# A change to a kernel

A Trainium2 kernel in raw Bass. Each change is traced through the code before it is run; then its result is given, and at the end why.

## The inputs

From the reference program:

~~~python
D_MODEL = 1024
BATCH = 1
SEQ = 512
DEPTH = 2
CTX_LEN = 256
GRID_W = 64
BLOCK = 128
WINDOW = 128
ROPE_BASE = 10000.0
EPS = 1e-6
N_MOD = 6
D_FF = 4 * D_MODEL
A_HEADS = 4
A_HEAD_DIM = D_MODEL // 8
A_WIDTH = A_HEADS * A_HEAD_DIM
A_GATES = 4 * A_HEADS
B_HEADS = 8
B_KV_HEADS = 2
B_HEAD_DIM = D_MODEL // 16
B_WIDTH = B_HEADS * B_HEAD_DIM
B_KV_WIDTH = B_KV_HEADS * B_HEAD_DIM
AB_IN = 4 * A_WIDTH + A_GATES + B_WIDTH + 2 * B_KV_WIDTH
AB_OUT = A_WIDTH + B_WIDTH
C_HEADS = 8
C_KV_HEADS = 2
C_HEAD_DIM = D_MODEL // 8
C_WIDTH = C_HEADS * C_HEAD_DIM
C_KV_WIDTH = C_KV_HEADS * C_HEAD_DIM
C_IN = C_WIDTH + 2 * C_KV_WIDTH
D_MIX = D_MODEL
HEAD_DIM = 64
A_WIDTH_2 = A_HEADS * HEAD_DIM
A_CHUNK = 128
B_DK = 64
B_DV = 64
B_WIDTH_2 = B_HEADS * B_DV
B_CONV = 4
B_CHUNK = 64
C_HEADS_2 = 4
C_DK = 32
C_DV = 64
C_KEY = C_HEADS_2 * C_DK
C_WIDTH_2 = C_HEADS_2 * C_DV
C_RANK = 16
C_TAU = 16.0
C_CHUNK = 64
D_FF_2 = 2816
ALPHA = (2.0 * DEPTH) ** 0.25
EPS_2 = 1e-5
def setup_inputs(seed=0):
    out = dict(first_inputs(seed))
    for name, value in second_inputs(seed + 1).items():
        if name != "x":
            out[name + "_2"] = value
    return out
def setup_inputs(seed=0):
    import zlib
    import numpy as np
    out = dict(_drawn_inputs(seed))
    spreads = {}
    factors = {'norm1_g': 3.129,
     'mlstm_norm_g': 8.0,
     'swa_q_norm_g': 8.0,
     'swa_k_norm_g': 8.0,
     'swa_sink': 8.0,
     'c_q_norm_g': 8.0,
     'c_k_norm_g': 8.0,
     'sgu_ln_g_2': 8.0,
     'sgu_ln_b_2': 57.543,
     'sgu_b_2': 3.502,
     'gdn_norm_g_2': 2.838,
     'gla_gate_b_2': 8.0,
     'gla_norm_g_2': 5.131}
    for name, (base, spread) in spreads.items():
        noise = np.random.default_rng([zlib.crc32(name.encode()), seed]).standard_normal(out[name].shape)
        drawn = base * np.exp(spread * noise) if base else spread * noise
        out[name] = __import__('jax').numpy.asarray(drawn.astype(out[name].dtype))
    for name, factor in factors.items():
        out[name] = (out[name] * factor).astype(out[name].dtype)
    return out
~~~

## The kernel

This version passes the check below. Parts that the changes do not touch are left out, as marked.

~~~python
from contextlib import ExitStack
import numpy as np
import concourse.bass as bass
from concourse import mybir
F32 = mybir.dt.float32
F32R = mybir.dt.float32r
ALU = mybir.AluOpType
ACT = mybir.ActivationFunctionType
AX = mybir.AxisListType.X
P = 128
D = 1024
KD = D // P
CTX = 256
SEQ = 512
TOK = CTX + SEQ
NT = TOK // P
NCT = CTX // P
NLT = SEQ // P
# ... lines 19 to 42 left out
SECOND = [("m_ge", 128), ("sel", 1024), ("selp", 512), ("m_gla", 128), ("bd_gla", 256),
# ... lines 44 to 46 left out
    for name, cols in names:
# ... lines 48 to 51 left out
FIRST_AT, N_FIRST = offsets(FIRST)
SECOND_AT, N_SECOND = offsets(SECOND)
# ... lines 54 to 86 left out
def ftiles(w, cols, kt=KD):
# ... lines 88 to 102 left out
def ttiles(w, cols, kt=KD):
# ... lines 104 to 132 left out
        self.sem = sem
# ... lines 134 to 138 left out
    def next(self, who, step=1):
        self.seen[who] = self.seen.get(who, 0) + step
        return self.seen[who]
# ... lines 142 to 147 left out
        self.first = 0
# ... lines 149 to 155 left out
def program(nc, xT_d, vec_d, shared_d, first_d, second_d, gup_d, sguw_d, sgub_d, crow_d, ada_d, w_d, out_d):
    with ExitStack() as ctx:
        def sb(name, cols):
            return ctx.enter_context(nc.sbuf_tensor(name, [P, cols], F32))
        def signal(name):
            return Signal(ctx.enter_context(nc.semaphore(name)))
# ... lines 162 to 165 left out
        XH = ctx.enter_context(nc.sbuf_tensor("XH", [P, 2 * KD, TOK], F32))
        X, H = XH[:, 0:KD, :], XH[:, KD:2 * KD, :]
# ... lines 168 to 174 left out
        con2 = sb("con2", max(N_FIRST, N_SECOND))
        mods = ctx.enter_context(nc.sbuf_tensor("mods", [P, 2, 2, 48], F32))
        amul = ctx.enter_context(nc.sbuf_tensor("amul", [P, 2, 2, 2, 8], F32))
        cs = ctx.enter_context(nc.sbuf_tensor("cs", [P, 8, 2], F32))
        small = sb("small", 160)
        PS = ctx.enter_context(nc.psum_tensor("PS", [P, 8, 512], F32))
        def V(name, i=0, n=1):
            return vec[:, VOFF[name][0] + i:VOFF[name][0] + i + n]
        def C(name, i=0, n=P):
            if name in SHARED_AT:
                return con[:, SHARED_AT[name] + i:SHARED_AT[name] + i + n]
            at = FIRST_AT[name] if name in FIRST_AT else SECOND_AT[name]
            return con2[:, at + i:at + i + n]
        def area(at, *dims, of=arena):
            n = int(np.prod(dims))
            assert at + n <= ARENA, (at, n)
            a = of[:, at:at + n]
            if len(dims) == 2:
                return a.rearrange("p (a b) -> p a b", a=dims[0])
            if len(dims) == 3:
                return a.rearrange("p (a b c) -> p a b c", a=dims[0], b=dims[1])
            return a
# ... lines 197 to 200 left out
        small_loaded = signal("sgu_loaded")
# ... lines 202 to 210 left out
        dve_step = signal("dve_step")
# ... lines 212 to 225 left out
        def a_link(act, ins):
            ins.then_inc(act_step.sem, 1)
            act.wait_ge(act_step.sem, act_step.next("act"))
        def v_link(dve, ins):
            ins.then_inc(dve_step.sem, 1)
            dve.wait_ge(dve_step.sem, dve_step.next("dve"))
# ... lines 232 to 502 left out
        def split_dve(src, second, segs):
            def fn(dve):
                for k in range(KD):
                    for lo, hi in segs:
                        split_input(dve, src, second, k, lo, hi)
                    split_ahead(dve, k, 3)
            return fn
        def copy_act(dst, scale=1.0):
# ... lines 511 to 523 left out
        scratch = sb("scratch", 512)
        diags = scratch
        rstd = sb("rstd", 512)
        mean = sb("mean", 512)
        ada_extra = sb("ada_extra", 512)
        silu_ctx = sb("silu_ctx", D)
# ... lines 530 to 606 left out
        def modulate(l, n):
            def affine(act, k, lo, hi):
                for s, a, b in streams(lo, hi):
                    ins = nc.scalar.activation(H[:, k, a:b], H[:, k, a:b], ACT.Identity,
                                               bias=mods[:, l, s, 24 * n + k:24 * n + k + 1], scale=amul[:, l, s, n, k:k + 1])
                return ins
            return affine
        def layer_norm_affine(name, l):
            def affine(act, k, lo, hi):
                return nc.scalar.activation(X[:, k, lo:hi], H[:, k, lo:hi], ACT.Identity, bias=V(name + "_b", 8 * l + k),
                                            scale=V(name + "_g", 8 * l + k))
# ... lines 618 to 665 left out
        def head_norm(items, at):
            sq = [area(at + 512 * i, 512) for i in range(HSQ)]
            rs = [area(at + 512 * (HSQ + i), 512) for i in range(HRS)]
            per = -(-len(items) // -(-len(items) // HRS))
            def width(it):
                return it[0].shape[-1]
            def act_fn(act):
                for g in range(0, len(items), per):
                    group = range(g, min(g + per, len(items)))
                    for i in group:
                        if i >= HSQ:
                            act.wait_ge(hn_sum.sem, hn_sum.at("act", i - HSQ))
                        nc.scalar.activation(sq[i % HSQ][:, 0:width(items[i])], items[i][0], ACT.Square).then_inc(hn_sq.sem, 1)
                    for i in group:
                        act.wait_ge(hn_sum.sem, hn_sum.at("act", i))
                        if i >= HRS:
                            act.wait_ge(hn_done.sem, hn_done.at("act", i - HRS))
                        it = items[i]
                        ins = nc.scalar.activation(rs[i % HRS][:, 0:width(it)], PS[:, i % 8, 0:width(it)], ACT.Ln, bias=V(it[4]), scale=it[3])
                    a_link(act, ins)
                    for i in group:
                        r = rs[i % HRS][:, 0:width(items[i])]
                        nc.scalar.activation(r, r, ACT.Exp, scale=-0.5).then_inc(hn_std.sem, 1)
                hn_sum.advance("act", len(items))
                hn_done.advance("act", len(items))
            def pe_fn(pe):
                for i, it in enumerate(items):
                    pe.wait_ge(hn_sq.sem, hn_sq.at("pe", i))
                    if i >= 8:
                        pe.wait_ge(hn_std.sem, hn_std.at("pe", i - 8))
                    pe.matmul(PS[:, i % 8, 0:width(it)], C(it[2]), sq[i % HSQ][:, 0:width(it)], start=True, stop=True).then_inc(hn_sum.sem, 1)
                hn_sq.advance("pe", len(items))
                hn_std.advance("pe", len(items))
            def dve_fn(dve):
                for i, (src, dst, _, _, _, gain, extra) in enumerate(items):
                    r = rs[i % HRS][:, 0:src.shape[-1]]
                    dve.wait_ge(hn_std.sem, hn_std.at("dve", i))
                    ins = nc.vector.scalar_tensor_tensor(out=dst, in0=src, scalar=gain, in1=r, op0=ALU.mult, op1=ALU.mult)
                    if extra is not None:
                        v_link(dve, ins)
                        ins = nc.vector.tensor_tensor(dst, dst, extra, ALU.mult)
                    ins.then_inc(hn_done.sem, 1)
                hn_std.advance("dve", len(items))
            return pe_fn, act_fn, dve_fn
# ... lines 710 to 731 left out
        def attention(groups, scale, p_at, pt_at, by_diagonal):
# ... lines 733 to 779 left out
                                ins = pe.transpose(turned_ps, p_tile, C("ident"))
# ... lines 781 to 810 left out
                            nc.vector.tensor_scalar(diag(u), C("ident"), col(u, 5), None, ALU.mult).then_inc(at_n.sem, 1)
# ... lines 812 to 817 left out
            def act_fn(act):
                for i in range(n + 4):
# ... lines 820 to 828 left out
                    if 2 <= i < n + 2:
# ... lines 830 to 837 left out
                        nc.scalar.activation(turned[gi % 2][:, 0:kt, j * P:j * P + P], src, ACT.Copy).then_inc(at_tc.sem, 1)
# ... lines 839 to 878 left out
        def split_hidden(h_hi, h, h_lo):
            def post(dve, o, lo, hi):
                dve.wait_ge(evac[o.who].sem, o.freed)
                v_link(dve, high_part(h_hi(lo, hi), h(lo, hi)))
                nc.vector.tensor_tensor(h_lo(lo, hi), h(lo, hi), h_hi(lo, hi).bitcast(F32), ALU.subtract).then_inc(hidden_ready.sem, 1)
# ... lines 884 to 929 left out
        def gates_act(act):
# ... lines 931 to 934 left out
            nc.scalar.activation(T1, T1, ACT.Ln, bias=V("one")[0:64]).then_inc(gate_act.sem, 1)
# ... lines 936 to 939 left out
        def gates_dve(dve):
# ... lines 941 to 951 left out
            nc.vector.tensor_tensor(g_, g_, F_, ALU.subtract).then_inc(gate_rows.sem, 1)
# ... lines 953 to 982 left out
        def mlstm_pe(pe):
# ... lines 984 to 1000 left out
            for n, (i, s) in enumerate(STEPS):
# ... lines 1002 to 1009 left out
                for d in range(2):
                    a, b, _ = reach(d, s, lo, hi)
                    for u in range(a // P, b // P):
                        first = 0 if d == 0 or lo else u
                        last = lo // P + u if d == 0 else hi // P - 1
# ... lines 1015 to 1017 left out
        def mlstm_act(act):
# ... lines 1019 to 1023 left out
            for n, (i, s) in enumerate(STEPS):
# ... lines 1025 to 1029 left out
                for d in range(2):
                    a, b, q = reach(d, s, lo, hi)
                    bias = gt[:, s, d, h:h + 1]
# ... lines 1033 to 1084 left out
        def mlstm_out_act(act):
            rs = small[:, 136:160]
            a_link(act, nc.scalar.activation(rs, rs, ACT.Ln, bias=V("eps1"), scale=1.0 / P))
            nc.scalar.activation(rs, rs, ACT.Exp, scale=-0.5).then_inc(mo_std.sem, 1)
# ... lines 1089 to 1094 left out
        def mlstm_out_dve(dve):
# ... lines 1096 to 1101 left out
            for h in range(4):
                rows = qa[:, h, :].rearrange("p (t c) -> p t c", c=P)
                nc.vector.tensor_tensor(rows, rows, row_sq[:, h, :].unsqueeze(2).to_broadcast([P, NT, P]), ALU.mult).then_inc(mo_ht.sem, 1)
# ... lines 1105 to 1168 left out
        up_, vp_ = area(0, 2, 512), area(1024, 2, 512)
        qkv = area(2048, 12, 512)
        zp = area(8192, 4, 512)
        de, be = area(10240, 512), area(10752, 512)
        qg, kg = area(11264, 512), area(11776, 512)
        rg = area(12288, 2, 512)
        gl = area(13312, 512)
        vg = area(13824, 4, 256)
        ktok, vtok = area(14848, 4, 512), area(16896, 4, 512)
        SC = 14848
        XL = X[:, :, CTX:TOK]
        Y = H[:, :, CTX:TOK]
# ... lines 1181 to 1220 left out
        def conv_act(t):
            def late(act):
                act.wait_ge(cv.sem, cv.next("act"))
                nc.scalar.activation(qkv[:, t, :], area(SC + 2048 + 512 * (t % 4), 512), ACT.Silu).then_inc(cv_done.sem, 1)
            return late
        def in_plan(l):
            dsts = [up_[:, 0, :], up_[:, 1, :], vp_[:, 0, :], vp_[:, 1, :]] + [qkv[:, m, :] for m in range(12)] \
                + [zp[:, m, :] for m in range(4)] + [be, de, qg, kg, rg[:, 0, :], rg[:, 1, :], gl]
            t = []
            for i, d in enumerate(dsts):
                if i < 4:
                    t.append(ftile(x_x, LAT, "act", func_act(to_lat(d), ACT.Gelu_apprx_tanh)))
                elif i < 16:
                    t.append(ftile(x_x, LAT, "act", copy_act(to_lat(d)), post=conv_dve(l, i - 4), late=conv_act(i - 4)))
                elif i < 20 or i in (24, 25):
                    t.append(ftile(x_x, LAT, "act", func_act(to_lat(d), ACT.Silu)))
                else:
                    t.append(ftile(x_x, LAT, "dve", copy_dve(to_lat(d))))
            t.append(ttile(x_x, range(NCT, NT), 2, "act", copy_act(lambda lo, hi: vg[:, lo // P - NCT, :])))
            return together(t, 4)
        def mix_plan():
# ... lines 1242 to 1246 left out
            banks.first = 2
            tiles = with_sums([ftile(x_x, LAT, "dve", ev_for(m)) for m in range(KD)], "mean")
            banks.first = 0
# ... lines 1250 to 1272 stand in the diff
            pe.wait_ge(sg_sq.sem, sg_sq.next("pe"))
            for t in range(2):
                ins = pe.matmul(PS[:, 1, :], C("ones"), sq2[:, t, :], start=(t == 0), stop=(t == 1))
            ins.then_inc(sg_t.sem, 1)
            pe.wait_ge(sg_v.sem, sg_v.next("pe"))
            for n in range(NLT):
                for t in range(2):
# ... lines 1280 to 1391 stand in the diff
        kbeta = area(19968, 4, 512)
        (gr_exp, gr_rows, gr_r4, gr_t, gr_tc, gr_kv) = (signal(n) for n in (
            "gdn_gate_exps", "gdn_row_args", "gdn_rows", "gdn_rows_turned", "gdn_rows_token_major", "gdn_kv_turned"))
        def rows_act(act, l):
# ... lines 1396 to 1401 left out
            nc.scalar.activation(small[0:8, 56:57], V("a_log", l)[0:8], ACT.Exp).then_inc(gr_exp.sem, 1)
# ... lines 1403 to 1405 left out
            nc.scalar.activation(R4[64:72, :], s1, ACT.Exp).then_inc(gr_r4.sem, 1)
            act.wait_ge(gr_t.sem, gr_t.next("act"))
            nc.scalar.activation(R4T, PS[:, 0, :].rearrange("p (a b) -> p a b", a=4), ACT.Copy).then_inc(gr_tc.sem, 1)
# ... lines 1409 to 1414 stand in the diff
            v_link(dve, nc.vector.tensor_scalar(s0, s0, small[0:8, 56:57], -1.0, ALU.mult, ALU.mult))
            v_link(dve, nc.vector.tensor_tensor_scan(r, C("rs128", 0, 512)[0:8], s0, 0.0, ALU.mult, ALU.add))
            r3 = r.rearrange("p (c t) -> p c t", t=P)
            nc.vector.tensor_tensor(s1.rearrange("p (c t) -> p c t", t=P), r3[:, :, P - 1:P].to_broadcast([8, 4, P]), r3,
                                    ALU.subtract).then_inc(gr_rows.sem, 1)
# ... lines 1420 to 1449 left out
            def chunk(self, n):
                return self.all[:, n // 2, P * (n % 2):P * (n % 2) + P]
# ... lines 1452 to 1458 stand in the diff
            return XH[rows, 2 * h + n // 2, P * (n % 2) + cols.start:P * (n % 2) + cols.stop]
        def lt_blocks(q):
            return XH[quad(q), :, 0:CTX].rearrange("p k (a t) -> p t k a", a=2)[:, 32 * q:32 * q + 32, :, :]
        def lt_cols(rows, heads, cols):
            return XH[rows, 2 * heads.start:2 * heads.stop, 0:CTX].rearrange("p k (a t) -> p k a t", a=2)[:, :, :, cols]
        def half(h):
            return slice(64 * (h % 2), 64 * (h % 2) + 64)
# ... lines 1466 to 1480 stand in the diff
                pe.matmul(PS[:, 0, :], C("selp", P * p)[0:8], R4[0:8, :], start=True, stop=True).then_inc(so_beta.sem, 1)
                for s in range(2):
# ... lines 1483 to 1493 left out
                        ins = pe.matmul(PS[:, 2 + 4 * s, P * n:P * n + P], qkv[half(s), 4 + p, P * n:P * n + P],
                                        kbeta[half(s), p, P * n:P * n + P], start=True, stop=True)
# ... lines 1496 to 1501 stand in the diff
                    h, n, i = 4 * g + m // 4, m % 4, 16 * g + m
                    pe.matmul(PS[quad(1), g, 32 * m:32 * m + 32], lt(h, n, quad(0), quad(1)), X64[quad(0), i, 0:32], start=True, stop=True)
                    ins = pe.matmul(PS[quad(3), 2 + g, 32 * m:32 * m + 32], lt(h, n, quad(2), quad(3)), X64[quad(2), i, 0:32],
# ... lines 1505 to 1520 left out
            for r in range(4):
# ... lines 1522 to 1524 left out
                for m in range(8):
                    ins = pe.matmul(PS[TOP, r, 64 * m:64 * m + 64], lt(2 * r + m // 4, m % 4, LOW, TOP), X64[LOW, 8 * r + m, :],
                                    start=True, stop=True)
                ins.then_inc(so_z.sem, 1)
# ... lines 1529 to 1538 stand in the diff
                    nc.scalar.activation(Y32[quad(q), 16 * g:16 * g + 16, :], PS[quad(q), q - 1 + g, :].rearrange("p (m c) -> p m c", m=16),
                                         ACT.Copy).then_inc(so_yc.sem, 1)
            for g in range(2):
                act.wait_ge(so_off.sem, so_off.next("act"))
                nc.scalar.activation(X64[quad(1), 16 * g:16 * g + 16, 0:32], PS[quad(1), 4 + g, :].rearrange("p (m c) -> p m c", m=16),
                                     ACT.Copy, scale=-1.0).then_inc(so_offa.sem, 1)
            for r in range(4):
                act.wait_ge(so_z.sem, so_z.next("act"))
                if r >= 2:
                    act.wait_ge(so_top.sem, so_top.at("act", r - 2))
# ... lines 1549 to 1558 stand in the diff
                dve.wait_ge(so_in.sem, so_in.next("dve"))
# ... lines 1560 to 1566 left out
                for s in range(2):
                    A, products = pt_of(2 * p + s).all, [PS[:, i + 4 * s, :].rearrange("p (a b) -> p a b", a=2) for i in (2, 3)]
                    dve.wait_ge(so_exp.sem, so_exp.next("dve"))
# ... lines 1570 to 1589 stand in the diff
                for q in (0, 2):
                    nc.vector.tensor_scalar(lt_cols(quad(q), slice(4 * g, 4 * g + 4), slice(32 * q + 32, 32 * q + 64)),
                                            PS[quad(q), 4 + q + g, :].rearrange("p (k a c) -> p k a c", k=8, a=2), -1.0, None,
                                            ALU.mult).then_inc(so_offv.sem, 1)
            for r in range(4):
                dve.wait_ge(so_top.sem, so_top.next("dve"))
                nc.vector.tensor_scalar(lt_cols(LOW, slice(2 * r, 2 * r + 2), TOP), PS[LOW, 4 + r, :].rearrange("p (k a c) -> p k a c", k=4, a=2),
# ... lines 1597 to 1604 stand in the diff
            "rec_exp_rows", "rec_exp_spread", "rec_qk_decayed", "rec_total_spread", "rec_total_exp", "rec_k_product", "rec_rest", "rec_solved",
            "rec_u", "rec_update", "rec_state", "rec_outputs"))
        def rec_pe(pe):
# ... lines 1608 to 1614 left out
            for p in range(4):
                if p >= 2:
                    pe.wait_ge(re_qd.sem, re_qd.next("pe"))
                pe.matmul(PS[:, 1 + p % 2, :], C("selp", P * p)[0:8], egx[0:8, :], start=True, stop=True).then_inc(re_eg.sem, 1)
            pe.wait_ge(re_gtx.sem, re_gtx.at("pe", 0))
            for n in range(4):
                cols = slice(P * n, P * n + P)
# ... lines 1622 to 1637 left out
                for h in range(8):
                    ins = pe.matmul(PS[half(h), 4 + h // 2, cols], uu[:, 64 * h:64 * h + 64], pt_of(h).chunk(n), start=(n == 0), stop=True,
                                    skip_group_check=True)
# ... lines 1641 to 1644 left out
        def rec_act(act):
            nc.scalar.activation(egx[0:8, :], de[0:8, :], ACT.Exp).then_inc(re_eg0.sem, 1)
            act.wait_ge(re_gt.sem, re_gt.next("act"))
            nc.scalar.activation(gtot, PS[:, 0, 0:16].rearrange("p (q n) -> p q n", q=4), ACT.Exp).then_inc(re_gtx.sem, 1)
            for n in range(4):
# ... lines 1650 to 1652 left out
                nc.scalar.activation(uu, PS[:, 3 if n == 0 else 2, :], ACT.Copy).then_inc(re_u.sem, 1)
            re_o.advance("act", 4)
        def rec_dve(dve):
# ... lines 1656 to 1660 left out
            for n in range(4):
                if n >= 1:
                    dve.wait_ge(re_w.sem, re_w.next("dve"))
                    nc.vector.tensor_tensor(rr, vtok[:, n, :], PS[:, 0, :], ALU.subtract).then_inc(re_r.sem, 1)
                if n < 3:
# ... lines 1666 to 1670 left out
                    else:
                        nc.vector.tensor_tensor(S, S, gtot[:, :, n:n + 1].to_broadcast([P, 4, P]), ALU.mult)
                        v_link(dve, nc.vector.tensor_tensor(tS, update, blocks_of, ALU.mult))
                        nc.vector.tensor_tensor(S, S, tS, ALU.add).then_inc(re_sn.sem, 1)
# ... lines 1675 to 1681 stand in the diff
        def second_loads(l):
            def fn(act):
# ... lines 1684 to 1689 stand in the diff
        stages = []
        def add(pe=None, act=None, dve=None, barrier=True):
            stages.append((pe, act, dve, barrier))
        def add_gemm(tiles, before=None):
            tiles[0]["input_ready"] = (xlo_ready, Fresh.need)
            def act_fn(e):
                if before:
                    before(e)
                gemm_evac(e, "act", tiles)
            add(lambda e: gemm_pe(e, tiles), act_fn, lambda e: gemm_evac(e, "dve", tiles), barrier="sums" not in tiles[-1])
        class Norms:
            affine = 0
        def add_norm(segs, eps, centred, affine, summed=True, before=None, last=False):
# ... lines 1703 to 1707 left out
            add(None if summed else lambda e: norm_pe(e, segs),
                lambda e: norm_act(e, segs, eps, centred, affine, summed), dve_fn, barrier=last)
# ... lines 1710 to 1728 left out
        add_gemm(c_plan(), before=rope_act)
# ... lines 1730 to 1735 left out
        add_gemm(mlp_plans(1, LAT))
        add_split(X, True, LAT)
# ... lines 1738 to 1752 stand in the diff
            add_gemm(ffn_plans(l))
            add_norm(LAT, "eps2", True, layer_norm_affine("ln3", l), last=(l == 1))
# ... lines 1755 to 1777 left out
        def _(pool):
            for n in Splits.order:
                slot = n % RING
                pool.wait_ge(hi_ready.sem, n - RAW_SLABS + 1)
                nc.gpsimd.tensor_tensor(ring_lo[:, slot, :, :], ring[:, slot, :, :], ring_hi[:, slot, :, :].bitcast(F32),
                                        ALU.subtract).then_inc(lo_ready.sem, 1)
        @block.sync
        def _(sp):
# ... lines 1786 to 1791 left out
            for k in range(KD):
                sp.wait_ge(affine_done.sem, Norms.affine - KD + k + 1)
                sp.dma_start(out_d[P * k:P * k + P, :], X[:, k, CTX:TOK]).then_inc(stored.sem, 16)
            sp.wait_ge(stage.sem, 3 * sum(barrier for _, _, _, barrier in stages))
            sp.wait_ge(stored.sem, 16 * KD)
def kernel(**inputs):
# ... lines 1798 to 1808 left out
    packed = dict(
# ... lines 1810 to 1817 left out
        gdn_g=np.tile(a["gdn_norm_g_2"], (1, 2)).T, gla_gb=columns(a["gla_gate_b_2"]), gla_g=np.tile(a["gla_norm_g_2"], (1, 2)).T,
# ... lines 1819 to 1840 left out
    shared, first, second = consts()
    arrays = dict(
        xT=np.concatenate([a["ctx"][0], a["x"][0]], 0).T, vec=vec, shared=shared, first=first, second=second,
        gup=a["gla_gate_up_2"], sguw=a["sgu_w_2"].transpose(0, 3, 1, 2), sgub=a["sgu_b_2"].reshape(2, 512), crow=crow, ada_later=ada_later,
        weights=w_all)
    nc = bacc.Bacc("TRN2", target_bir_lowering=False, num_devices=1)
    ins, args = {}, []
# ... lines 1848 to 1855 left out
~~~

## The check

Each version is built for the chip and then run in the instruction-level simulator with its race detector on. The run must end, and the outputs must be finite and agree with the reference within bounds. A version can fail by a data race, a semaphore race, a deadlock, NaN or inf, wrong values, a read of memory that it has not written, or a refusal by the build. The simulator fills memory that was never written with NaN and refuses most reads of bytes that still belong to an earlier tile. The race detector takes semaphore waits and drains, with what follows from them, as order. Queue order serves between TensorE's matmuls and transposes, except in the row-tile case below; on another engine it does not order a compute instruction's write after an earlier compute instruction's read, whatever the distance. It also counts as data races, when nothing orders them, two engines on one PSUM bank and 32-partition quadrant, reads included; two matmuls from different row tiles of one tiling mode into one bank and quadrant; and two Pool instructions in which different Q7 cores both read or both write the same 16 partitions, the cores being counted from each operand's start partition. A wait on an engine's compute instruction covers its earlier compute instructions. Most reads of SBUF or PSUM bytes last written under another tensor's name are refused, padding included.

## Change 1, to the kernel above

~~~diff
--- before.py
+++ after.py
@@ -1250,23 +1250,27 @@
             return together(tiles, 4)
         sg_mean, sg_sq, sg_std, sg_v, sg_t, sg_tc, sg_z, sg_w = (signal(n) for n in (
             "sgu_centred", "sgu_squares", "sgu_std", "sgu_v_normed", "sgu_v_turned", "sgu_v_token_major", "sgu_mixed", "sgu_w_masked"))
-        wsT = area(SC, 4, P)
-        bs_row = area(SC + 512, 512)
-        gup = area(SC + 1024, P)
-        vt = area(SC + 1536, 4, 256)
-        sq2 = area(SC + 2560, 2, 512)
-        def sgu_act(act):
-            act.wait_ge(sg_mean.sem, sg_mean.next("act"))
-            for t in range(2):
-                ins = nc.scalar.activation(sq2[:, t, :], vp_[:, t, :], ACT.Square)
-            ins.then_inc(sg_sq.sem, 1)
-            act.wait_ge(sg_t.sem, sg_t.next("act"))
-            a_link(act, nc.scalar.activation(rstd[:], PS[:, 1, :], ACT.Ln, bias=V("eps2"), scale=1.0 / 256))
-            nc.scalar.activation(rstd[:], rstd[:], ACT.Exp, scale=-0.5).then_inc(sg_std.sem, 1)
-            act.wait_ge(sg_t.sem, sg_t.next("act"))
-            nc.scalar.activation(vt[:, 0:2, :], PS[:, 2, :].rearrange("p (a b) -> p a b", a=2), ACT.Copy)
-            nc.scalar.activation(vt[:, 2:4, :], PS[:, 3, :].rearrange("p (a b) -> p a b", a=2), ACT.Copy).then_inc(sg_tc.sem, 1)
-        def sgu_pe(pe):
+        wsT = con2[:, N_SECOND:N_SECOND + 4 * P].rearrange("p (a b) -> p a b", a=4)
+        bs_row = scratch
+        gup = ada_extra[:, 0:P]
+        sq2 = Y[:, 6:8, :]
+        def vt(n, cols):
+            return Y[:, 6 + n // 2, 256 * (n % 2) + cols.start:256 * (n % 2) + cols.stop]
+        bc, e1, e2, kdec = (area(4096 + 512 * i, 512) for i in range(4))
+        pTg = area(4096, 4, 512)
+        Sg = area(6144, 8, 256)
+        kdt = area(10752, 4, P)
+        gtg = small[:, 48:56]
+        (ga_low, ga_arg, ga_log, ga_cum, ga_exp, ga_prod, ga_kt, ga_ktc, ga_s, ga_pt, ga_st, ga_state, ga_o) = (signal(n) for n in (
+            "gla_gate_product", "gla_gate_arg", "gla_gate_log", "gla_decay_sums", "gla_decays", "gla_decayed_qk", "gla_k_turned",
+            "gla_k_token_major", "gla_scores", "gla_scores_masked", "gla_updates", "gla_states", "gla_outputs"))
+        GS = (4, 5, 2, 3)
+        UPDATE_BANKS = ((6, 7), (2, 3))
+        def update_bank(c):
+            return PS[:, UPDATE_BANKS[c % 2][c // 4], 256 * (c // 2 % 2):256 * (c // 2 % 2) + 256]
+        def units_pe(pe, l):
+            pe.wait_ge(small_loaded.sem, 64 + 48 * l)
+            pe.matmul(PS[:, 4, :], gup[0:16, :], gl[0:16, :], start=True, stop=True).then_inc(ga_low.sem, 1)
             for t in range(2):
                 ins = pe.matmul(PS[:, 0, :], C("ones"), vp_[:, t, :], start=(t == 0), stop=(t == 1))
             ins.then_inc(sg_z.sem, 1)
@@ -1280,112 +1284,122 @@
                     ins = pe.transpose(PS[:, 2 + n // 2, 256 * (n % 2) + P * t:256 * (n % 2) + P * t + P],
                                        vp_[:, t, P * n:P * n + P], C("ident"))
             ins.then_inc(sg_t.sem, 1)
+            pe.wait_ge(ga_prod.sem, ga_prod.next("pe"))
+            for n in range(NLT):
+                ins = pe.transpose(PS[:, 5, P * n:P * n + P], kdec[:, P * n:P * n + P], C("ident"))
+            ins.then_inc(ga_kt.sem, 1)
             pe.wait_ge(sg_tc.sem, sg_tc.next("pe"))
+            pe.wait_ge(ga_ktc.sem, ga_ktc.next("pe"))
+            for c in range(7):
+                o, n = 64 * (c % 2), c // 2
+                ins = pe.matmul(update_bank(c), kdt[o:o + 64, n, :], vg[o:o + 64, n, :], start=True, stop=True)
+            ins.then_inc(ga_st.sem, 1)
             pe.wait_ge(sg_w.sem, sg_w.next("pe"))
             for h in range(4):
                 o = 64 * (h % 2)
                 for n in range(NLT):
-                    dst = PS[o:o + 64, 4 + h // 2, P * n:P * n + P]
-                    pe.matmul(dst, vt[:, n, 64 * h:64 * h + 64], wsT[:, h, :], start=True, stop=False)
+                    dst = PS[o:o + 64, h // 2, P * n:P * n + P]
+                    pe.matmul(dst, vt(n, slice(64 * h, 64 * h + 64)), wsT[:, h, :], start=True, stop=False)
                     ins = pe.matmul(dst, C("ones")[0:1, 0:64], bs_row[0:1, P * h:P * h + P], start=False, stop=True)
             ins.then_inc(sg_z.sem, 1)
-        def sgu_dve(dve, l):
-            dve.wait_ge(small_loaded.sem, 64 + 48 * l)
-            nc.vector.tensor_tensor(wsT, wsT, C("m_ge").unsqueeze(1).to_broadcast([P, 4, P]), ALU.mult).then_inc(sg_w.sem, 1)
+            pe.wait_ge(ga_state.sem, ga_state.next("pe"))
+            for h in range(4):
+                for n in range(NLT):
+                    a, b = 32 * h, P * n
+                    ins = pe.matmul(PS[:, GS[h], b:b + P], kg[a:a + 32, b:b + P], qg[a:a + 32, b:b + P], start=True, stop=True)
+                ins.then_inc(ga_s.sem, 1)
+            pe.wait_ge(ga_pt.sem, ga_pt.next("pe", 4))
+            for n in range(NLT):
+                for p in range(2):
+                    for j in range(2):
+                        h = 2 * p + j
+                        ins = pe.matmul(PS[64 * j:64 * j + 64, 6 + p, P * n:P * n + P], vg[:, n, 64 * h:64 * h + 64],
+                                        pTg[:, n, P * h:P * h + P], start=True, stop=False, skip_group_check=True)
+                    for c in (2 * n, 2 * n + 1):
+                        if c >= 1:
+                            ins = pe.matmul(PS[:, 6 + p, 64 * c:64 * c + 64], Sg[:, c, P * p:P * p + P], qg[:, 64 * c:64 * c + 64],
+                                            start=False, stop=True, skip_group_check=True)
+            ins.then_inc(ga_o.sem, 1)
+        def units_act(act, l):
+            act.wait_ge(ga_low.sem, ga_low.next("act"))
+            a_link(act, nc.scalar.activation(bc, PS[:, 4, :], ACT.Identity, bias=V("gla_gb", l)))
+            a_link(act, nc.scalar.activation(e1, bc, ACT.Abs))
+            a_link(act, nc.scalar.activation(e1, e1, ACT.Exp, scale=-1.0))
+            nc.scalar.activation(e1, e1, ACT.Ln, bias=V("one")).then_inc(ga_log.sem, 1)
+            act.wait_ge(sg_mean.sem, sg_mean.next("act"))
+            for t in range(2):
+                ins = nc.scalar.activation(sq2[:, t, :], vp_[:, t, :], ACT.Square)
+            ins.then_inc(sg_sq.sem, 1)
+            act.wait_ge(sg_t.sem, sg_t.next("act"))
+            a_link(act, nc.scalar.activation(rstd[:], PS[:, 1, :], ACT.Ln, bias=V("eps2"), scale=1.0 / 256))
+            nc.scalar.activation(rstd[:], rstd[:], ACT.Exp, scale=-0.5).then_inc(sg_std.sem, 1)
+            act.wait_ge(ga_cum.sem, ga_cum.next("act"))
+            nc.scalar.activation(e1, bc, ACT.Exp)
+            nc.scalar.activation(gtg, bc.rearrange("p (c t) -> p c t", t=64)[:, :, 63], ACT.Exp)
+            nc.scalar.activation(e2, bc, ACT.Exp, scale=-1.0)
+            nc.scalar.activation(kdec, kdec, ACT.Exp).then_inc(ga_exp.sem, 1)
+            act.wait_ge(sg_t.sem, sg_t.next("act"))
+            nc.scalar.activation(Y[:, 6, :], PS[:, 2, :], ACT.Copy)
+            nc.scalar.activation(Y[:, 7, :], PS[:, 3, :], ACT.Copy).then_inc(sg_tc.sem, 1)
+            act.wait_ge(ga_kt.sem, ga_kt.next("act"))
+            nc.scalar.activation(kdt, PS[:, 5, :].rearrange("p (a b) -> p a b", a=4), ACT.Copy).then_inc(ga_ktc.sem, 1)
+        def centre_v_dve(dve):
             dve.wait_ge(sg_z.sem, sg_z.next("dve"))
             v_link(dve, nc.vector.tensor_scalar(mean[:], PS[:, 0, :], 1.0 / 256, None, ALU.mult))
             for t in range(2):
                 ins = nc.vector.tensor_tensor(vp_[:, t, :], vp_[:, t, :], mean[:], ALU.subtract)
             ins.then_inc(sg_mean.sem, 1)
+        def mask_w_dve(dve, l):
+            dve.wait_ge(small_loaded.sem, 64 + 48 * l)
+            nc.vector.tensor_tensor(wsT, wsT, C("m_ge").unsqueeze(1).to_broadcast([P, 4, P]), ALU.mult).then_inc(sg_w.sem, 1)
+        def norm_v_dve(dve, l):
             dve.wait_ge(sg_mean.sem, sg_mean.next("dve"))
             dve.wait_ge(sg_std.sem, sg_std.next("dve"))
             for t in range(2):
                 v_link(dve, nc.vector.tensor_tensor(vp_[:, t, :], vp_[:, t, :], rstd[:], ALU.mult))
                 ins = nc.vector.tensor_scalar(vp_[:, t, :], vp_[:, t, :], V("sgu_g", 2 * l + t), V("sgu_b", 2 * l + t), ALU.mult, ALU.add)
             ins.then_inc(sg_v.sem, 1)
+        def sgu_out_dve(dve):
             dve.wait_ge(sg_z.sem, sg_z.next("dve"))
             for t in range(2):
-                nc.vector.tensor_tensor(Y[:, t, :], up_[:, t, :], PS[:, 4 + t, :], ALU.mult)
-        bc, qd_, kx, kdec = (area(SC + 2048 + 512 * i, 512) for i in range(4))
-        kdt = area(SC + 4096, 4, P)
-        pTg = area(SC + 4608, 4, 512)
-        Sg = area(SC + 6656, 9, 256)
-        blocks = area(0, 256)
-        gtg = small[:, 48:56]
-        (ga_low, ga_arg, ga_log, ga_cum, ga_exp, ga_prod, ga_kt, ga_ktc, ga_s, ga_pt, ga_st, ga_state, ga_o) = (signal(n) for n in (
-            "gla_gate_product", "gla_gate_arg", "gla_gate_log", "gla_decay_sums", "gla_decays", "gla_decayed_qk", "gla_k_turned",
-            "gla_k_token_major", "gla_scores", "gla_scores_masked", "gla_updates", "gla_states", "gla_outputs"))
-        GS = (0, 1, 6, 7)
-        def update_bank(c):
-            return PS[:, 2 + 2 * (c % 2) + c // 4, 256 * (c // 2 % 2):256 * (c // 2 % 2) + 256]
-        def gla_act(act, l):
-            act.wait_ge(ga_low.sem, ga_low.next("act"))
-            a_link(act, nc.scalar.activation(bc, PS[:, 0, :], ACT.Identity, bias=V("gla_gb", l)))
-            a_link(act, nc.scalar.activation(qd_, bc, ACT.Abs))
-            a_link(act, nc.scalar.activation(qd_, qd_, ACT.Exp, scale=-1.0))
-            nc.scalar.activation(qd_, qd_, ACT.Ln, bias=V("one")).then_inc(ga_log.sem, 1)
-            act.wait_ge(ga_cum.sem, ga_cum.next("act"))
-            nc.scalar.activation(qd_, bc, ACT.Exp)
-            nc.scalar.activation(gtg, bc.rearrange("p (c t) -> p c t", t=64)[:, :, 63], ACT.Exp)
-            nc.scalar.activation(kx, bc, ACT.Exp, scale=-1.0)
-            nc.scalar.activation(kdec, kdec, ACT.Exp).then_inc(ga_exp.sem, 1)
-            act.wait_ge(ga_kt.sem, ga_kt.next("act"))
-            nc.scalar.activation(kdt, PS[:, 1, :].rearrange("p (a b) -> p a b", a=4), ACT.Copy).then_inc(ga_ktc.sem, 1)
-        def gla_dve(dve, l):
+                nc.vector.tensor_tensor(Y[:, t, :], up_[:, t, :], PS[:, t, :], ALU.mult)
+        def gla_decay_dve(dve):
             dve.wait_ge(ga_log.sem, ga_log.next("dve"))
-            v_link(dve, nc.vector.scalar_tensor_tensor(out=bc, in0=bc, scalar=0.0, in1=qd_, op0=ALU.min, op1=ALU.subtract))
-            v_link(dve, nc.vector.tensor_scalar(kx, bc, 1.0 / 16.0, None, ALU.mult))
-            v_link(dve, nc.vector.tensor_tensor_scan(bc, C("rs64", 0, 512), kx, 0.0, ALU.mult, ALU.add))
+            v_link(dve, nc.vector.scalar_tensor_tensor(out=bc, in0=bc, scalar=0.0, in1=e1, op0=ALU.min, op1=ALU.subtract))
+            v_link(dve, nc.vector.tensor_scalar(e2, bc, 1.0 / 16.0, None, ALU.mult))
+            v_link(dve, nc.vector.tensor_tensor_scan(bc, C("rs64", 0, 512), e2, 0.0, ALU.mult, ALU.add))
             b3 = bc.rearrange("p (c t) -> p c t", t=64)
             nc.vector.tensor_tensor(kdec.rearrange("p (c t) -> p c t", t=64), b3[:, :, 63:64].to_broadcast([P, 8, 64]), b3,
                                     ALU.subtract).then_inc(ga_cum.sem, 1)
+        def gla_products_dve(dve):
             dve.wait_ge(ga_exp.sem, ga_exp.next("dve"))
-            nc.vector.scalar_tensor_tensor(out=qd_, in0=qg, scalar=32 ** -0.5, in1=qd_, op0=ALU.mult, op1=ALU.mult)
-            nc.vector.tensor_tensor(kx, kx, kg, ALU.mult)
             nc.vector.tensor_tensor(kdec, kdec, kg, ALU.mult).then_inc(ga_prod.sem, 1)
-            v_link(dve, nc.vector.memset(Sg[:, 0, :], 0.0))
+            nc.vector.scalar_tensor_tensor(out=qg, in0=qg, scalar=32 ** -0.5, in1=e1, op0=ALU.mult, op1=ALU.mult)
+            nc.vector.tensor_tensor(kg, kg, e2, ALU.mult)
+        def gla_states_dve(dve):
             dve.wait_ge(ga_st.sem, ga_st.next("dve"))
-            for c in range(7):
-                nc.vector.tensor_scalar(Sg[:, c + 1, :], Sg[:, c, :], gtg[:, c:c + 1], None, ALU.mult)
-                v_link(dve, nc.vector.tensor_tensor(blocks, update_bank(c), C("bd_gla", 0, 256), ALU.mult))
-                v_link(dve, nc.vector.tensor_tensor(Sg[:, c + 1, :], Sg[:, c + 1, :], blocks, ALU.add))
+            for odd in range(2):
+                for b in range(2):
+                    cs_ = [c for c in range(odd, 7, 2) if c // 4 == b]
+                    ins = nc.vector.tensor_tensor(Sg[:, cs_[0] + 1:cs_[-1] + 2:2, :],
+                                                  PS[:, UPDATE_BANKS[odd][b], 0:256 * len(cs_)].rearrange("p (a b) -> p a b", a=len(cs_)),
+                                                  C("bd_gla", 0, 256).unsqueeze(1).to_broadcast([P, len(cs_), 256]), ALU.mult)
+            v_link(dve, ins)
+            for c in range(1, 7):
+                ins = nc.vector.scalar_tensor_tensor(out=Sg[:, c + 1, :], in0=Sg[:, c, :], scalar=gtg[:, c:c + 1], in1=Sg[:, c + 1, :],
+                                                     op0=ALU.mult, op1=ALU.add)
+                if c < 6:
+                    v_link(dve, ins)
+            ins.then_inc(ga_state.sem, 1)
+        def gla_mask_dve(dve):
             for h in range(4):
                 dve.wait_ge(ga_s.sem, ga_s.next("dve"))
                 nc.vector.tensor_tensor(pTg[:, :, P * h:P * h + P], PS[:, GS[h], :].rearrange("p (n t) -> p n t", n=4),
                                         C("m_gla").unsqueeze(1).to_broadcast([P, 4, P]), ALU.mult).then_inc(ga_pt.sem, 1)
+        def gla_out_dve(dve):
             dve.wait_ge(ga_o.sem, ga_o.next("dve"))
             for p in range(2):
                 nc.vector.tensor_copy(Y[:, 6 + p, :], PS[:, 6 + p, :])
-        def gla_pe(pe, l):
-            pe.wait_ge(small_loaded.sem, 64 + 48 * l)
-            pe.matmul(PS[:, 0, :], gup[0:16, :], gl[0:16, :], start=True, stop=True).then_inc(ga_low.sem, 1)
-            pe.wait_ge(ga_prod.sem, ga_prod.next("pe"))
-            for n in range(NLT):
-                ins = pe.transpose(PS[:, 1, P * n:P * n + P], kdec[:, P * n:P * n + P], C("ident"))
-            ins.then_inc(ga_kt.sem, 1)
-            pe.wait_ge(ga_ktc.sem, ga_ktc.next("pe"))
-            for c in range(7):
-                o, n = 64 * (c % 2), c // 2
-                ins = pe.matmul(update_bank(c), kdt[o:o + 64, n, :], vg[o:o + 64, n, :], start=True, stop=True)
-            ins.then_inc(ga_st.sem, 1)
-            for h in range(4):
-                for n in range(NLT):
-                    a, b = 32 * h, P * n
-                    ins = pe.matmul(PS[:, GS[h], b:b + P], kx[a:a + 32, b:b + P], qd_[a:a + 32, b:b + P], start=True, stop=True)
-                ins.then_inc(ga_s.sem, 1)
-            pe.wait_ge(ga_pt.sem, ga_pt.next("pe", 4))
-            for n in range(NLT):
-                for p in range(2):
-                    for j in range(2):
-                        h = 2 * p + j
-                        pe.matmul(PS[64 * j:64 * j + 64, 6 + p, P * n:P * n + P], vg[:, n, 64 * h:64 * h + 64],
-                                  pTg[:, n, P * h:P * h + P], start=True, stop=False, skip_group_check=True)
-                    for c in (2 * n, 2 * n + 1):
-                        ins = pe.matmul(PS[:, 6 + p, 64 * c:64 * c + 64], Sg[:, c, P * p:P * p + P], qd_[:, 64 * c:64 * c + 64],
-                                        start=False, stop=True, skip_group_check=True)
-            ins.then_inc(ga_o.sem, 1)
-        gla_norm = [head_norm([(Y[:, 6 + p, :], Y[:, 6 + p, :], "blk64", 1.0 / 64, "eps2", V("gla_g", l), rg[:, p, :]) for p in range(2)], SC)
-                    for l in range(2)]
         l2_qk = head_norm([(qkv[:, t, :], qkv[:, t, :], "blk64", 1.0, "epsl", 0.125 if t < 4 else 1.0, None) for t in range(8)], SC)
         R4 = area(18944, 512)
         R4T = area(19456, 4, P)
@@ -1409,6 +1423,7 @@
         def rows_dve(dve, l):
             r = de[0:8]
             s0, s1 = rstd[0:8, :], mean[0:8, :]
+            dve.wait_ge(small_loaded.sem, 64 + 48 * l)
             v_link(dve, nc.vector.memset(R4, 0.0))
             dve.wait_ge(gr_exp.sem, gr_exp.next("dve"))
             v_link(dve, nc.vector.scalar_tensor_tensor(out=s0, in0=r, scalar=0.0, in1=s0, op0=ALU.max, op1=ALU.add))
@@ -1452,7 +1467,7 @@
         def pair(view512):
             return Block4(view512.rearrange("p (a b) -> p a b", a=2))
         def pt_of(h):
-            return pair(area(512 * h, 512)) if h < 4 else pair(H[:, h - 2, CTX:TOK])
+            return pair(area(22016 + 512 * h, 512)) if h < 4 else pair(H[:, h - 2, CTX:TOK])
         def lt_of(h):
             return XH[:, 2 * h:2 * h + 2, 0:CTX]
         def lt(h, n, rows, cols):
@@ -1466,15 +1481,15 @@
         def quad(q):
             return slice(32 * q, 32 * q + 32)
         LOW, TOP, FULL = slice(0, 64), slice(64, 128), slice(0, 128)
-        X64 = area(10752, 32, 64)
-        LD, XD = area(12800, 32, 32), area(13824, 32, 32)
-        Y32, Y64 = area(12800, 32, 32), area(13824, 16, 64)
+        X64 = area(4096, 32, 64)
+        LD, XD = area(18944, 32, 32), silu_ctx[:].rearrange("p (a b) -> p a b", a=32)
+        Y32, Y64 = area(6144, 32, 32), area(7168, 16, 64)
         outer = area(24064, 256)
         (so_beta, so_kb, so_kk, so_in, so_arg, so_exp, so_L, so_x, so_y, so_yc, so_off, so_offa, so_offv, so_z, so_zc, so_top, so_topc) = (signal(n) for n in (
             "solve_beta_spread", "solve_beta_keys", "solve_key_products", "solve_inputs", "solve_decay_args", "solve_decays", "solve_L",
             "solve_inverses32", "solve_y32", "solve_y32_copied", "solve_off32", "solve_off32_by_act", "solve_off32_by_dve", "solve_y64",
             "solve_y64_copied", "solve_off64", "solve_off64_copied"))
-        def solve_pe(pe):
+        def form_pe(pe):
             for p in range(4):
                 if p >= 1:
                     pe.wait_ge(so_kb.sem, so_kb.at("pe", p - 1))
@@ -1496,6 +1511,7 @@
                 ins.then_inc(so_kk.sem, 1)
             so_kb.advance("pe", 4)
             so_L.advance("pe", 8)
+        def solve_pe(pe):
             pe.wait_ge(so_x.sem, so_x.next("pe"))
             for g in range(2):
                 for m in range(16):
@@ -1529,10 +1545,11 @@
                 if r >= 1:
                     corner(r - 1)
             corner(3)
-        def solve_act(act):
+        def form_act(act):
             for h in range(8):
                 act.wait_ge(so_arg.sem, so_arg.next("act"))
                 nc.scalar.activation(pt_of(h).all, pt_of(h).all, ACT.Exp).then_inc(so_exp.sem, 1)
+        def solve_act(act):
             for g in range(2):
                 act.wait_ge(so_y.sem, so_y.next("act"))
                 for q in (1, 3):
@@ -1549,10 +1566,9 @@
                 nc.scalar.activation(Y64[TOP, 8 * (r % 2):8 * (r % 2) + 8, :], PS[TOP, r, :].rearrange("p (m c) -> p m c", m=8),
                                      ACT.Copy).then_inc(so_zc.sem, 1)
             so_top.advance("act", 4)
-        def solve_dve(dve):
-            nc.vector.memset(X64[quad(0), :, 32:64], 0.0)
+        def form_dve(dve):
             v_link(dve, nc.vector.memset(XD, 0.0))
-            nc.vector.memset(area(13824, 1024)[:, 0:1024:33], 1.0)
+            nc.vector.memset(silu_ctx[:, 0:1024:33], 1.0)
             for p in range(4):
                 dve.wait_ge(so_beta.sem, so_beta.next("dve"))
                 nc.vector.tensor_tensor(kbeta[:, p, :], qkv[:, 4 + p, :], PS[:, 0, :], ALU.mult).then_inc(so_kb.sem, 1)
@@ -1570,20 +1586,38 @@
                     v_link(dve, nc.vector.tensor_tensor(lt_of(2 * p + s), A, products[0], ALU.mult))
                     nc.vector.tensor_tensor(A, A, products[1], ALU.mult).then_inc(so_L.sem, 1)
             so_kk.advance("dve", 4)
-            for q in range(4):
-                ins = nc.vector.transpose(LD[quad(q), :, :], lt_blocks(q))
-            v_link(dve, ins)
-            for j in range(31):
+        def rows_dve_of_inverse(dve, first, last):
+            for j in range(first, last):
                 below, cols = 31 - j, j + 1
                 o = outer[:, 0:below * cols].rearrange("p (i c) -> p i c", i=below)
                 v_link(dve, nc.vector.tensor_tensor(o, LD[:, j + 1:32, j].unsqueeze(2).to_broadcast([P, below, cols]),
                                                     XD[:, j, 0:cols].unsqueeze(1).to_broadcast([P, below, cols]), ALU.mult))
                 v_link(dve, nc.vector.tensor_tensor(XD[:, j + 1:32, 0:cols], XD[:, j + 1:32, 0:cols], o, ALU.subtract))
+        def solve_dve(dve, l):
+            def blocks_in(q):
+                return nc.vector.transpose(LD[quad(q), :, :], lt_blocks(q))
+            blocks_in(0)
+            blocks_in(1)
+            centre_v_dve(dve)
+            blocks_in(2)
+            gla_decay_dve(dve)
+            v_link(dve, blocks_in(3))
+            mask_w_dve(dve, l)
+            norm_v_dve(dve, l)
+            gla_products_dve(dve)
+            rows_dve_of_inverse(dve, 0, 10)
+            gla_states_dve(dve)
+            rows_dve_of_inverse(dve, 10, 24)
+            sgu_out_dve(dve)
+            gla_mask_dve(dve)
+            rows_dve_of_inverse(dve, 24, 31)
             for q in range(4):
-                if q < 3:
-                    nc.vector.transpose(X64[quad(q), :, 32 * (q % 2):32 * (q % 2) + 32].rearrange("p m c -> p c m"),
-                                        XD[quad(q), :, :].rearrange("p i c -> p c i"))
-                ins = nc.vector.transpose(lt_blocks(q), XD[quad(q), :, :])
+                nc.vector.transpose(lt_blocks(q), XD[quad(q), :, :])
+            gla_out_dve(dve)
+            nc.vector.memset(X64[quad(0), :, 32:64], 0.0)
+            for q in range(3):
+                ins = nc.vector.transpose(X64[quad(q), :, 32 * (q % 2):32 * (q % 2) + 32].rearrange("p m c -> p c m"),
+                                          XD[quad(q), :, :].rearrange("p i c -> p c i"))
             ins.then_inc(so_x.sem, 1)
             for g in range(2):
                 dve.wait_ge(so_off.sem, so_off.next("dve"))
@@ -1597,8 +1631,8 @@
                                         -1.0, None, ALU.mult).then_inc(so_topc.sem, 1)
         S = area(11264, 4, P)
         uu = area(11776, 512)
-        tS = area(12288, 4, P)
-        egx = area(12800, 512)
+        tS = area(13824, 4, P)
+        egx = area(14336, 512)
         gtot = small[:, 64:80].rearrange("p (q n) -> p q n", q=4)
         rr = area(13312, 512)
         (re_eg0, re_eg, re_qd, re_gt, re_gtx, re_w, re_r, re_t, re_u, re_s, re_sn, re_o) = (signal(n) for n in (
@@ -1675,7 +1709,8 @@
             dve.wait_ge(re_o.sem, re_o.next("dve", 4))
             for p in range(4):
                 nc.vector.tensor_copy(Y[:, 2 + p, :], PS[:, 4 + p, :])
-        gdn_norm = [head_norm([(Y[:, 2 + p, :], Y[:, 2 + p, :], "blk64", 1.0 / 64, "eps2", V("gdn_g", l), zp[:, p, :]) for p in range(4)], SC)
+        mix_norm = [head_norm([(Y[:, 2 + p, :], Y[:, 2 + p, :], "blk64", 1.0 / 64, "eps2", V("gdn_g", l), zp[:, p, :]) for p in range(4)]
+                              + [(Y[:, 6 + p, :], Y[:, 6 + p, :], "blk64", 1.0 / 64, "eps2", V("gla_g", l), rg[:, p, :]) for p in range(2)], SC)
                     for l in range(2)]
         def rope_act(act):
             act.dma_start(con2[:, FIRST_AT["cos128"]:N_FIRST], first_d[:, FIRST_AT["cos128"]:N_FIRST]).then_inc(rope_loaded.sem, 16)
@@ -1684,6 +1719,9 @@
                 if l == 0:
                     act.dma_start(con2[:, 0:N_SECOND], second_d).then_inc(small_loaded.sem, 16)
                 act.dma_start(wsT, sguw_d[l]).then_inc(small_loaded.sem, 16)
+            return fn
+        def third_loads(l):
+            def fn(act):
                 act.dma_start(bs_row[0:1, :], sgub_d[l:l + 1]).then_inc(small_loaded.sem, 16)
                 act.dma_start(gup[0:16, :], gup_d[l]).then_inc(small_loaded.sem, 16)
             return fn
@@ -1738,15 +1776,13 @@
         for l in range(2):
             add_gemm(ffn_plans(l), before=second_loads(l))
             add_norm(LAT, "eps2", True, layer_norm_affine("ln1", l))
-            add_gemm(in_plan(l))
-            add(sgu_pe, sgu_act, lambda e, l=l: sgu_dve(e, l))
-            add(lambda e, l=l: gla_pe(e, l), lambda e, l=l: gla_act(e, l), lambda e, l=l: gla_dve(e, l))
-            add(*gla_norm[l])
+            add_gemm(in_plan(l), before=third_loads(l))
             add(*l2_qk)
             add(lambda e, l=l: rows_pe(e, l), lambda e, l=l: rows_act(e, l), lambda e, l=l: rows_dve(e, l))
-            add(solve_pe, solve_act, solve_dve)
+            add(form_pe, form_act, form_dve)
+            add(lambda e, l=l: (units_pe(e, l), solve_pe(e)), lambda e, l=l: (units_act(e, l), solve_act(e)), lambda e, l=l: solve_dve(e, l))
             add(rec_pe, rec_act, rec_dve)
-            add(*gdn_norm[l])
+            add(*mix_norm[l])
             add_split(H, True, LAT)
             add_gemm(mix_plan())
             add_norm(LAT, "eps2", True, layer_norm_affine("ln2", l))
~~~

### Trace

1. The diff, in order.
 - Buffers: `wsT` moves to `con2` after `N_SECOND`, `bs_row` to `scratch`, `gup` to `ada_extra`, and `sq2`/`vt` to `Y[:, 6:8]`. `bc, e1, e2, kdec` go to arena 4096..6144, `pTg` to 4096..6144, `Sg` to 6144..8192 (8 slots) and `kdt` to 10752..11264.
 - Banks: `GS = (4, 5, 2, 3)`, and `UPDATE_BANKS` is 6,7 for even c and 2,3 for odd c.
 - The sgu and gla programs merge into `units_pe`/`units_act` and small DVE functions. Decayed q and k are now written in place in `qg` and `kg`.
 - `rows_dve` gains a `small_loaded` wait.
 - `pt_of(h<4)` moves to 22016..24064. `X64` goes to 4096, `LD` to 18944, `XD` to `silu_ctx`, and `Y32`/`Y64` to 6144 and 7168.
 - `solve_*` splits into `form_*` and `solve_*`, and `solve_dve` interleaves the unit work.
 - `tS` and `egx` move to 13824 and 14336. The norms merge into `mix_norm` (6 items), loads split into `third_loads`, and stages are reordered.

2. Arena lifetimes. qkv is 2048..8192, with k tiles at 4096..6144 and v tiles at 6144..8192. Does `bc` destroy k before use? The last printed k reads are in `form_dve` (`kbeta`) and `form_pe`, one barriered stage earlier. `rec_dve` reads `vtok`. `pt_of` ends at 24064, where `outer` begins, and `kbeta` ends at 22016. `LD` covers `R4` and `R4T`. `R4` is read in `form_pe`, and the full list of `R4T` readers is left out. `kdt` covers `be`, while `de` at 10240 survives for `egx`. `tS` and `egx` cover `vg`, whose last printed reader is `units_pe`. `rg` at 12288..13312 is now untouched, as the later norm needs. No printed overlap is live.

3. Constants and loads. `wsT` needs `con2` to hold `N_SECOND + 512` columns. The size is `max(N_FIRST, N_SECOND)`, and the tables are partly left out, so this stays open. For l=0 `small_loaded` gets con2, wsT, bs_row and gup, 4*16 = 64; for l=1 it gets 48 more, 112. Both equal `64 + 48 * l`. Does `l2_qk` read `blk64` before the wait? If `blk64` is a SECOND constant, that read no longer follows any printed wait on its load. Its table line is left out, so this is not counted.

4. PE banks in `units_pe`. Bank 4 (`ga_low`) is read by ACT into `bc`. Bank 0 is read by DVE for `mean`, and `sg_sq` follows `sg_mean`. Bank 1 is read by ACT `Ln`, followed by `sg_std`, `sg_v` and the PE wait. Banks 2,3 hold transposes, closed by `sg_tc`. Bank 5 is closed by `ga_ktc`. Updates c=0,2,4,6 use row tile 0 and banks 6,7; c=1,3,5 use row tile 64 and banks 2,3. No bank mixes those two row tiles. The mixed outputs return to banks 0,1 after both earlier readers. Scores use banks 4,5,2,3, one row tile (32h) per bank, after `ga_state`, which covers the DVE reads of the updates. Outputs in 6,7 follow `ga_pt`. Bank order closes.

5. State recurrence. For odd=0, b=0, `cs_ = [0,2]`, so slots 1:4:2 = 1,3. For b=1, `[4,6]` gives 5,7. For odd=1, `[1,3]` gives 2,4 and `[5]` gives 6. The PSUM columns 0 and 256 match `256 * (c // 2 % 2)`. Then `v_link`, and c=1..6 adds `Sg[c]*gtg[c]` into slot c+1, linked each time until the last, which increments `ga_state`. Slot 0 is never written; PE skips it with `if c >= 1`. Slot 1 is the c=0 update, which equals the old result from a zero start. The values are right.

6. Deadlock. DVE takes `sg_z`, `ga_log`, `small_loaded`, `sg_std`, `ga_exp`, `ga_st`, `sg_z`, then four `ga_s`, then `ga_o`. ACT gives `ga_log`, `sg_sq`, `sg_std`, `ga_exp`, `sg_tc`, `ga_ktc`. PE waits `sg_v` before the transposes, then `ga_prod`, `sg_tc`, `ga_ktc`, `sg_w`, `ga_state`, `ga_pt`. Each producer precedes the wait on it, with no cycle.

7. Visibility of the in-place decayed q and k to PE. `qg` and `kg` are written after the `ga_prod` increment, but scores are issued after `ga_state`, which is on a later DVE instruction. That covers both writes. PE reads the final values.

8. Same-engine order inside `gla_products_dve`:
 `nc.vector.tensor_tensor(kdec, kdec, kg, ALU.mult).then_inc(ga_prod.sem, 1)`
 `nc.vector.scalar_tensor_tensor(out=qg, in0=qg, ...)`
 `nc.vector.tensor_tensor(kg, kg, e2, ALU.mult)`
 The first instruction reads all of `kg` (11776..12288). The third writes the same 512 columns on 128 partitions. Is there a DVE wait between them? The `ga_prod` increment is waited on only by PE. The middle instruction has neither increment nor wait. By the check, queue order on an engine other than TensorE does not order a write after an earlier read, whatever the distance. The Trainium skill's VectorE page likewise warns that the DRAIN between DVE operations is no data-visibility fence; its measurements concern read-after-write, so the finding rests on the check's rule. The old code wrote the product to `kx`, leaving `kg` only read, so the in-place form creates this pair. `form_dve` has the same shape with a link: `v_link` on the instruction reading `A` into `lt_of`, then `A` rewritten. Here nothing orders the pair, for either l.

9. Could an indirect order close it? The next DVE wait, `v_link` in `rows_dve_of_inverse(dve, 0, 10)`, comes after the `kg` write. PE's response to `ga_prod` reaches DVE only through `ga_st`, later still. The wait on `ga_exp` precedes the read. The suspicion stands on every schedule.

10. Remaining DVE pairs. `blocks_in(q)` reads the L blocks, and the rewriting transposes come after many links. The `X64` clear follows `ga_o`, which covers PE's reads of `pTg`. ACT's `Y32` write over `Sg` follows `so_y`, itself after `so_x`. The `X64` transposes write quadrant 0 columns 0:32, disjoint from the clear at 32:64. `Y[:, 6:8]` goes from sq2 to vt to output, each following its PE reads through `sg_std`/`sg_t` and `ga_o`. These close.

11. Weighing. Arithmetic, banks and semaphore counts hold on the printed lines. The `con2` extent and the home of `blk64` cannot be settled. The unordered read and later write of `kg` on VectorE is certain and met in the first units stage, so the race detector is expected to report a data race.

Verdict before the run: it fails with a data race (chance of passing: 6 in 100).

### Result

The version passed the check. It also gave the right result on a Trainium2 chip.

## Why change 1 passed

A near version failed with a data race:

~~~text
RaceCondition: Single-core race (core 0)
READ(con2) without proper synchronization with prior op WRITE(con2) that updates sgu_loaded to 16, but this READ only waited on sgu_loaded >= 0. The prior op is SDMA packets on HWDGE queue of Activation (qActDynamicHW) engines 0,1,2,3,4,5,6,7,8,9,10,11,12,13,14,15 (#166 on engine 0).
Prior Instruction I-21115 : ACT DMACopy wait:S[stage_done]>=42 out=[dt.float32@con2_set:[[3584, 128], [1, 3072]]] in=[dt.float32@second_dram_set:[[3072, 128], [1, 3072]]] queue=qActDynamicHW mode=Copy oob_is_err=True cce_op=AluOpType.bypass single_packet=False ant_dge_precooked=True  update:S[sgu_loaded]+=16
[cut]
~~~

From that version to this one:

~~~diff
--- before.py
+++ after.py
@@ -1424,4 +1424,5 @@
             r = de[0:8]
             s0, s1 = rstd[0:8, :], mean[0:8, :]
+            dve.wait_ge(small_loaded.sem, 64 + 48 * l)
             v_link(dve, nc.vector.memset(R4, 0.0))
             dve.wait_ge(gr_exp.sem, gr_exp.next("dve"))
~~~

The riskiest place on the printed lines is the load of the second constants. `second_loads` starts the DMA into `con2[:, 0:N_SECOND]` on the ACT queue and increments `small_loaded`, whose semaphore is `sgu_loaded`. Before the change, `sgu_dve` waited for that count at the start of its stage, ahead of the `l2_qk` and `rows_dve` stages. Now those stages come first, and the moved wait in `mask_w_dve` is later.

`rows_dve` gains `dve.wait_ge(small_loaded.sem, 64 + 48 * l)` ahead of its scan, which reads `C("rs128", 0, 512)[0:8]`. The count is 64 at l=0 (con2, `wsT`, `bs_row` and `gup`, 16 each) and 112 at l=1. The stage's barrier then carries the order to later readers such as `C("selp", P * p)`.

The near version lacks only this wait. Its message shows a READ of con2 that waited on `sgu_loaded >= 0` against the 3072-column DMA. The reader is not named; it is likely the `rs128` scan. The deciding rule, from the message and the skill's DMA page, is that a wait on the full count of the completion semaphore shows that a DMA has landed. A stage barrier does not.

The message's con2 row is 3584 columns, which is 3072 + 512, so `wsT` fits exactly.

The trace in hindsight. Steps 8 and 9 decided the forecast, and step 11 called the race on the pair in `gla_products_dve` certain: `nc.vector.tensor_tensor(kdec, kdec, kg, ALU.mult)` and the later `nc.vector.tensor_tensor(kg, kg, e2, ALU.mult)`. The printed code does show no wait between them, yet the run reported no race. Why the detector accepts the pair is not established by what is printed. The page cited in step 8 measures stale reads after writes. It reports no measurement of a write after a read, so it gave no support for harm from one. "Certain" was too strong.

Step 1 noted that "`rows_dve` gains a `small_loaded` wait", but no step asked which read needs it. The reordered stages and the `C("rs128", 0, 512)` operand would have pointed to it, though the table that holds `rs128` is left out. Step 3 raised the right hazard, but only for `blk64`, and left it open. Its other open point, the width of con2, is settled by the message.

To carry over. When stages are reordered ahead of the stage that waited for a DMA load, list every read of the loaded buffer in the stages that now come first, and find a wait on the full completion count before each one.
